# A change to a kernel

A Trainium2 kernel in raw Bass. Each change is traced through the code before it is run; then its result is given, and at the end why.

## The inputs

From the reference program:

~~~python
D_MODEL = 2048
BATCH = 1
SEQ = 256
DEPTH = 1
CHUNK = 64
WINDOW = 128
WINDOW_CHUNKS = WINDOW // CHUNK
ATTN_WIDTH = D_MODEL // 2
ATTN_HEAD_DIM = 64
ATTN_HEADS = ATTN_WIDTH // ATTN_HEAD_DIM
ATTN_KV_HEADS = max(1, ATTN_HEADS // 8)
ATTN_KV_WIDTH = ATTN_KV_HEADS * ATTN_HEAD_DIM
RET_WIDTH = D_MODEL - ATTN_WIDTH
RET_HEADS = 4
RET_HEAD_DIM = RET_WIDTH // RET_HEADS
D_MIX = ATTN_WIDTH + RET_WIDTH
D_FF = ((8 * D_MODEL // 3 + 255) // 256) * 256
ROPE_BASE = 10000.0
EPS = 1e-6
IN_SPLITS = (ATTN_WIDTH, ATTN_KV_WIDTH, ATTN_KV_WIDTH, RET_WIDTH, RET_WIDTH, RET_WIDTH, RET_WIDTH)
D_IN = sum(IN_SPLITS)
kernel_name = 'hybrid_swa_sink_retention_macaron'
_drawn_inputs = setup_inputs
def setup_inputs(seed: int = 0) -> dict:
    key = jax.random.key(seed)
    ks = jax.random.split(key, 16)
    def normal(k, shape, scale):
        return jax.random.normal(k, shape, jnp.float32) * scale
    return {
        'x': normal(ks[0], (BATCH, SEQ, D_MODEL), 1.0),
        'norm_ffn1_w': 1.0 + normal(ks[1], (DEPTH, D_MODEL), 0.02),
        'ffn1_w_gate': normal(ks[2], (DEPTH, D_MODEL, D_FF), D_MODEL ** -0.5),
        'ffn1_w_up': normal(ks[3], (DEPTH, D_MODEL, D_FF), D_MODEL ** -0.5),
        'ffn1_w_down': normal(ks[4], (DEPTH, D_FF, D_MODEL), D_FF ** -0.5),
        'norm_mix_w': 1.0 + normal(ks[5], (DEPTH, D_MODEL), 0.02),
        'w_in': normal(ks[6], (DEPTH, D_MODEL, D_IN), D_MODEL ** -0.5),
        'attn_sinks': normal(ks[7], (DEPTH, ATTN_HEADS), 1.0),
        'ret_gn_w': 1.0 + normal(ks[8], (DEPTH, RET_WIDTH), 0.02),
        'w_out': normal(ks[9], (DEPTH, D_MIX, D_MODEL), D_MIX ** -0.5),
        'norm_ffn2_w': 1.0 + normal(ks[10], (DEPTH, D_MODEL), 0.02),
        'ffn2_w_gate': normal(ks[11], (DEPTH, D_MODEL, D_FF), D_MODEL ** -0.5),
        'ffn2_w_up': normal(ks[12], (DEPTH, D_MODEL, D_FF), D_MODEL ** -0.5),
        'ffn2_w_down': normal(ks[13], (DEPTH, D_FF, D_MODEL), D_FF ** -0.5),
        'norm_final_w': 1.0 + normal(ks[14], (D_MODEL,), 0.02),
    }
def setup_inputs(seed=0):
    import zlib
    import numpy as np
    out = dict(_drawn_inputs(seed))
    spreads = {}
    factors = {'norm_ffn1_w': 5.322,
     'norm_mix_w': 3.399,
     'attn_sinks': 171.817,
     'ret_gn_w': 64.432,
     'norm_ffn2_w': 32.869,
     'norm_final_w': 21.64}
    for name, (base, spread) in spreads.items():
        noise = np.random.default_rng([zlib.crc32(name.encode()), seed]).standard_normal(out[name].shape)
        drawn = base * np.exp(spread * noise) if base else spread * noise
        out[name] = __import__('jax').numpy.asarray(drawn.astype(out[name].dtype))
    for name, factor in factors.items():
        out[name] = (out[name] * factor).astype(out[name].dtype)
    return out
~~~

## The kernel

This version passes the check below. Parts that the changes do not touch are left out, as marked.

~~~python
from contextlib import ExitStack
import numpy as np
import concourse.bass as bass
from concourse import mybir
P = 128
D = 2048
SEQ = 256
T = SEQ // P
KT = D // P
F = 5632
W = 512
NF = F // W
ND = D // W
D_IN = 5376
NI = 1 + D_IN // W
W_LAST = D_IN % W
CH = 64
HD = 64
KV = 2
QUAD = 4
NQ = 16 // QUAD
RH = 4
RD = 256
A_K, A_V, A_Q, R_Q, R_V, R_G = 0, 128, 256, 1280, 3328, 4352
EPS = 1e-6
RAW = 4
LEAD = 4
HALF = 2 * W
G_FFN = [0, 3 * NF + NI + 4]
G_IN = 3 * NF
G_OUT = G_IN + NI
HALVES = 8 * (G_FFN[1] + 3 * NF)
X_FFN = [2, 2 + 4 * NF + 8]
X_OUT = 2 + 4 * NF
FFN1, MIX, FFN2, FINAL = range(4)
PAIRS = KT // 2
LATE = 2
SQ = 32
TURNED = 8
EARLY = 4
SINGLE = 2 * EARLY
ALONE = 4
XT_PIECES = [(0, 1), (1, 2), (2, 4), (4, 6), (6, 8), (8, 10), (10, 12), (12, 16)]
XT_ON_ACT = 3
GATE_PIECES = [(0, 1), (1, 2), (2, 3), (3, 4), (4, 6), (6, 8), (8, 10), (10, 12), (12, 16)]
def piece_of(pieces, kt):
    return next(i for i, (a, b) in enumerate(pieces) if a <= kt < b)
def ends_slot(i):
    return GATE_PIECES[i][1] % 4 == 0
ALU = mybir.AluOpType
ACT = mybir.ActivationFunctionType
AX = mybir.AxisListType
# ... lines 53 to 55 left out
def build(nc, x_d, xT_d, g1, u1, d1, w_in, sinks_d, gn_d, w_out, g2, u2, d2, fw_d, ident_d, cos_d, sin_d,
          decay_d, out_d):
    ffn_w = [(g1, u1, d1), (g2, u2, d2)]
    with ExitStack() as ctx:
        def sb(name, shape, dt=F32, stack=ctx):
            return stack.enter_context(nc.sbuf_tensor(name, shape, dt))
        def sem(name):
            return ctx.enter_context(nc.semaphore(name))
# ... lines 64 to 90 left out
        w_hi = sb("w_hi", [P, LEAD, 2, W], F32R)
        w_lo = sb("w_lo", [P, LEAD, 2, W], F32R)
# ... lines 93 to 129 left out
        ps = ctx.enter_context(nc.psum_tensor("ps", [P, 8, W], F32))
        B_GATE, B_UP, B_DOWN = 0, 2, 4
# ... lines 132 to 150 left out
        xT_lo_ready = sem("xT_lo_ready")
# ... lines 152 to 154 left out
        rstd_ready = sem("rstd_ready")
# ... lines 156 to 209 left out
        def place(t, hh):
            return (hh % 2) * QUAD + t * 2 + hh // 2
        def x_bank(norm, p):
            return (0, 1, 2, 3, 4, 5, 2, 3)[p]
        def f32(ap):
            return ap.bitcast(F32)
        def rot_view(half, head):
            qk = proj[:, :, R_Q:R_V].rearrange("p t (q h d) -> p t q h d", q=2, h=RH)
            return qk[:, :, :, head, half * (RD // 2):(half + 1) * (RD // 2)]
        @block.sync
        def _(sp):
            def load(g, s, src, width=W):
                if not (isinstance(g, int) and g == 0):
                    sp.wait_ge(lo_ready, 8 * g + 2 * s - 6)
                dst = raw[:, s, :].rearrange("p (k c) -> p k c", k=4)[:, :, 0:width]
                sp.dma_start(dst, src).then_inc(raw_loaded[s], 16)
            def rows(w, r0, c0, width=W):
                return w[bass.ds(r0, 4 * P), bass.ds(c0, width)].rearrange("(k p) c -> p k c", p=P)
            def load_x(n):
                cols = slice(n * W, (n + 1) * W)
                sp.dma_start(x[:, :, cols], x_d.rearrange("(t p) c -> p t c", p=P)[:, :, cols]
                             ).then_inc(x_loaded[n], 16)
            def load_ffn_in(f, g, i, loaded=0):
                for part in range(2):
                    for s in range(4):
                        if 4 * part + s >= loaded:
                            load(g + part, s, rows(ffn_w[f][part], 4 * P * s, i * W))
                        if loaded and part == 1:
                            for n in {0: (0, 1), 1: (2,), 2: (3,)}.get(s, ()):
                                load_x(n)
            def load_ffn_down(f, g, i):
                for s in range(4):
                    load(g, s, rows(ffn_w[f][2], i * W, s * W))
            def load_ffn(f):
                load_ffn_in(f, G_FFN[f], 0, RAW * (f == 0))
# ... lines 245 to 257 left out
            def load_gate(i):
                kt0, kt1 = GATE_PIECES[i]
                s = kt0 // 4
                sp.dma_start(raw[:, s, (kt0 - 4 * s) * W:(kt1 - 4 * s) * W].rearrange("p (k c) -> p k c", k=kt1 - kt0),
                             g1[kt0 * P:kt1 * P, 0:W].rearrange("(k p) c -> p k c", p=P)
                             ).then_inc(raw_loaded[s] if ends_slot(i) else gate_piece_loaded[i], 16)
# ... lines 264 to 272 left out
            with sp.Fori(0, NI - 1) as b:
                for s in range(4):
                    load(b + G_IN, s, rows(w_in, 4 * P * s, b * W))
            for s in range(4):
                load(G_OUT - 1, s, rows(w_in, 4 * P * s, (NI - 1) * W, W_LAST), W_LAST)
            for part in range(2):
                for n in range(ND):
                    for u in range(2):
                        s = 2 * (n % 2) + u
                        load(G_OUT + 2 * part + n // 2, s, rows(w_out, D // 2 * part + 4 * P * u, n * W))
            load_ffn(1)
            ov = out_d.rearrange("(t p) c -> p t c", p=P)
            for n in range(ND):
                sp.wait_ge(first_out_ready, n + 1)
                sp.dma_start(ov[:, 0, n * W:(n + 1) * W], normed[:, 0, n * W:(n + 1) * W]).then_inc(stored, 16)
            for n in range(ND - 1):
                sp.wait_ge(dve_out_ready, n + 1)
                sp.dma_start(ov[:, 1, n * W:(n + 1) * W], normed[:, 1, n * W:(n + 1) * W]).then_inc(stored, 16)
            sp.wait_ge(stored, 16 * T * ND)
        @block.tensor
        def _(pe):
            def half(g, k, a_hi, a_lo, kt, bank, first, last, width=W):
                pe.wait_ge(lo_ready, 8 * g + (k + 1))
                for j in range(2):
                    for t in range(T):
                        out = ps[:, bank + t, 0:width]
                        xh, xl = (a[:, kt + j, t * P:(t + 1) * P] for a in (a_hi, a_lo))
                        wh, wl = (w[:, k % LEAD, j, 0:width] for w in (w_hi, w_lo))
                        pe.matmul(out, xh, wh, start=first and j == 0, stop=False)
                        pe.matmul(out, xh, wl, start=False, stop=False)
                        mm = pe.matmul(out, xl, wh, start=False, stop=last and j == 1)
                mm.then_inc(half_used, 1)
            def early_half(k):
                outs = [ps[:, B_GATE + t, :] for t in range(T)]
                for j in range(2):
                    kt = 2 * k + j
                    pe.wait_ge((even_hi_ready, hi_ready)[j], k + 1)
                    if kt == 0:
                        pe.wait_ge(first_xT_hi_ready, 1)
                    else:
                        pe.wait_ge((even_xT_hi_ready, xT_hi_ready)[j], k + j)
                    for t in range(T):
                        pe.matmul(outs[t], xT_hi[:, kt, t * P:(t + 1) * P], w_hi[:, k % LEAD, j, :],
                                  start=kt == 0, stop=False)
                    pe.wait_ge((even_lo_ready, lo_ready)[j], k + 1)
                    for t in range(T):
                        pe.matmul(outs[t], xT_hi[:, kt, t * P:(t + 1) * P], w_lo[:, k % LEAD, j, :],
                                  start=False, stop=False)
                    pe.wait_ge((even_xT_lo_ready, xT_lo_ready)[j], k + 1)
                    for t in range(T):
                        mm = pe.matmul(outs[t], xT_lo[:, kt, t * P:(t + 1) * P], w_hi[:, k % LEAD, j, :],
                                       start=False, stop=False)
                mm.then_inc(half_used, 1)
            def turn(bank, col, src):
                return pe.transpose(ps[0:src.shape[1], bank, col:col + P], src, ident[:])
            def turn_x(norm, p):
                n = p // 2
                if p % 2 == 0:
                    pe.wait_ge(x_added, {MIX: X_FFN[0] + 4 * (NF - 1), FFN2: X_OUT + 4}[norm] + n + 1)
                bank = x_bank(norm, p)
                if n == 3:
                    pe.wait_ge(xT_lo_ready, PAIRS * norm + p - 4 + 1)
                elif (norm, p) == (MIX, 0):
                    pe.wait_ge(silu_done, T * NF)
                elif (norm, p) == (MIX, 2):
                    pe.wait_ge(h_ready, T * NF)
                elif (norm, p) == (FFN2, 0):
                    pe.wait_ge(rkT_ready, RH)
                    pe.wait_ge(rqT_ready, RH)
                elif (norm, p) == (FFN2, 2):
                    pe.wait_ge(retT_lo_ready, RH)
                    pe.wait_ge(y_raw_ready, T * RH)
                for j in range(2):
                    for t in range(T):
                        kt = 2 * p + j
                        mm = turn(bank, j * SEQ + t * P, x[:, t, kt * P:(kt + 1) * P])
                mm.then_inc(xT_turned, 1)
            def wide(norm, g, bank):
                for k in range(8):
                    if norm == FFN1 and bank == B_GATE and k < EARLY:
                        early_half(k)
                        continue
                    if norm is not None and bank == B_GATE:
                        pe.wait_ge(xT_lo_ready, PAIRS * norm + k + 1)
                    half(g, k, xT_hi, xT_lo, 2 * k, bank, k == 0, k == 7)
                    if norm == FFN2 and bank == B_GATE and 2 <= k < 6:
                        turn_x(norm, k + 2)
            def turn_last_h(f):
                pe.wait_ge(h_ready, 2 * (NF * f + NF - 1) + 2)
                for b in range(2):
                    for j in range(2):
                        for t in range(T):
                            mm = turn(B_GATE + b, j * SEQ + t * P, h[:, t, (2 * b + j) * P:(2 * b + j + 1) * P])
                    mm.then_inc(hT_turned, 1)
            def down(f, g, i, last=False):
                pe.wait_ge(hT_lo_ready, 2 * (NF * f + i) + 2)
                for n in range(ND):
                    if n > 0:
                        pe.wait_ge(x_added, 4 * i + (X_FFN[f] + n - 1))
                    for u in range(2):
                        half(g, 2 * n + u, hT_hi, hT_lo, 2 * u, B_DOWN + 2 * (n % 2), u == 0, u == 1)
                    if last and n == 1:
                        turn_last_h(f)
            def last_down(f, g):
                i = NF - 1
                pe.wait_ge(hT_lo_ready, 2 * (NF * f + i) + 2)
                for n in range(ND if f == 0 else ND - LATE):
                    pe.wait_ge(x_added, 4 * i + (X_FFN[f] + n - 1))
                    bank = B_DOWN + 2 * (n % 2)
                    for u in range(2):
                        half(g, 2 * n + u, last_hT_hi, last_hT_lo, 2 * u, bank, u == 0, u == 1)
                    if f == 0 and n in (1, 2):
                        turn_x(MIX, 2 * n - 2)
                        turn_x(MIX, 2 * n - 1)
                if f == 0:
                    for p in range(4, PAIRS):
                        turn_x(MIX, p)
                    return
                for t in range(T):
                    for n in range(ND - LATE, ND):
                        if t == 0:
                            pe.wait_ge(x_added, 4 * i + (X_FFN[f] + n - 1))
                        for kt in range(4):
                            if t == 0 and kt % 2 == 0:
                                pe.wait_ge(lo_ready, 8 * g + 2 * n + kt // 2 + 1)
                            out = ps[:, B_DOWN + 2 * (n % 2) + t, :]
                            wh, wl = (w[:, (2 * n + kt // 2) % LEAD, kt % 2, :] for w in (w_hi, w_lo))
                            xh, xl = (a[:, kt, t * P:(t + 1) * P] for a in (last_hT_hi, last_hT_lo))
                            pe.matmul(out, xh, wh, start=kt == 0, stop=False)
                            pe.matmul(out, xh, wl, start=False, stop=False)
                            mm = pe.matmul(out, xl, wh, start=False, stop=kt == 3)
                        mm.then_inc(last_done, 1)
            def ffn(f):
                norm = (FFN1, FFN2)[f]
                wide(norm, G_FFN[f], B_GATE)
                wide(norm, G_FFN[f] + 1, B_UP)
                if f == 0:
                    pe.wait_ge(ident_loaded, 16)
                def step(i, last=False):
                    g = 3 * i + (G_FFN[f] - 1)
                    pe.wait_ge(silu_done, 2 * i + T * NF * f)
                    wide(None, g, B_GATE)
                    pe.wait_ge(h_ready, 2 * i + T * NF * f)
                    wide(None, g + 1, B_UP)
                    down(f, g + 2, i - 1, last)
                with pe.Fori(1, NF - 1) as i:
                    step(i)
                step(NF - 1, last=True)
                last_down(f, G_FFN[f] + 3 * NF - 1)
            def logits(quad):
                pe.wait_ge(kT_ready, 6)
                pe.wait_ge(qT_ready, quad)
                pe.wait_ge(kT_in_ready, quad)
                for t in range(T):
                    for pair in range(2):
                        for r in range(2):
                            for c in range(2):
                                n = CH if t == 0 and c == 0 else 2 * CH
                                c0 = (t * 2 + pair) * P
                                mm = pe.matmul(ps[c * CH:(c + 1) * CH, B_DOWN + 2 + r, c0:c0 + n],
                                               qT[r * HD:(r + 1) * HD, t, pair * P + c * CH:pair * P + (c + 1) * CH],
                                               kT[r * HD:(r + 1) * HD, t, c, 0:n], start=True, stop=True)
                mm.then_inc(logits_ready, 1)
            def weigh(quad):
                pe.wait_ge(probsT_ready, quad)
                pe.wait_ge(v_in_ready, quad)
                for t in range(T):
                    for c in range(2):
                        for r in range(2):
                            out = ps[r * HD:(r + 1) * HD, B_DOWN + 2, :].rearrange("p (k s) -> p k s", k=2)
                            heads = probsT_of[:, r * QUAD + t * 2:r * QUAD + t * 2 + 2, c * CH:(c + 1) * CH]
                            mm = pe.matmul(out[:, :, t * P + c * CH:t * P + (c + 1) * CH], v[:, t, c, :], heads,
                                           start=True, stop=True)
                mm.then_inc(pv_done, 1)
            def in_projection():
                def pair(i, quad=None):
                    for e in range(2):
                        pe.wait_ge(proj_ready, 2 * i + (e + 1))
                        for k in range(8):
                            if quad is None and e == 0:
                                pe.wait_ge(xT_lo_ready, PAIRS * MIX + k + 1)
                            if quad is not None and (e, k) == (0, 3):
                                pe.wait_ge(attT_lo_ready, quad)
                            half(2 * i + (G_IN + e), k, xT_hi, xT_lo, 2 * k, B_GATE + 2 * e, k == 0, k == 7)
                            if quad is None and (e, k) == (1, 2):
                                pe.wait_ge(proj_ready, 2 + 1)
                                for g in range(KV):
                                    for t in range(T):
                                        mm = turn(B_DOWN, (g * T + t) * P,
                                                  proj[:, t, A_K + g * HD:A_K + (g + 1) * HD])
                                mm.then_inc(k_turned, 1)
                            if quad is not None and (e, k) == (0, 1):
                                pe.wait_ge(kT_ready, 6)
                                pe.wait_ge(q_in_ready, quad)
                                for t in range(T):
                                    for two in range(2):
                                        mm = turn(B_DOWN, (t * 2 + two) * P, q_in[:, t, two * P:(two + 1) * P])
                                mm.then_inc(q_turned, 1)
                            if quad is not None and (e, k) == (0, 3):
                                logits(quad)
                            if quad is not None and (e, k) == (1, 5):
                                weigh(quad)
                pair(0)
                with pe.Fori(1, NQ + 1) as quad:
                    pair(quad, quad)
                pe.wait_ge(proj_ready, 2 + NI - 2)
                for k in range(8):
                    half(G_OUT - 1, k, xT_hi, xT_lo, 2 * k, B_GATE, k == 0, k == 7, W_LAST)
            def retention_start(hd):
                pe.wait_ge(rot, 6 * (hd + 1))
                pe.wait_ge(proj_ready, 2 + NI)
                if hd:
                    pe.wait_ge(rqT_ready, hd)
                    pe.wait_ge(rkT_ready, hd)
                for qk in range(2):
                    for dt in range(2):
                        for t in range(T):
                            c0 = R_Q + qk * RH * RD + hd * RD + dt * P
                            mm = turn(B_GATE + qk, dt * SEQ + t * P, proj[:, t, c0:c0 + P])
                mm.then_inc(rqk_turned, 1)
            def retention_scores(hd):
                pe.wait_ge(rqT_ready, hd + 1)
                pe.wait_ge(rkT_ready, hd + 1)
                if hd:
                    pe.wait_ge(retT_lo_ready, hd)
                for m in range(T):
                    for dt in range(2):
                        mm = pe.matmul(ps[:, B_UP, 2 * P * m:2 * P * m + SEQ - m * P], rkT[:, dt, m * P:(m + 1) * P],
                                       rqT[:, dt, m * P:SEQ], start=dt == 0, stop=dt == 1)
                mm.then_inc(scores_done, 1)
            def retention_out(hd):
                pe.wait_ge(scores_ready, hd + 1)
                if hd:
                    pe.wait_ge(y_raw_ready, T * hd)
                for t in range(T):
                    for m in range(t + 1):
                        c0 = 2 * P * m + (t - m) * P
                        mm = pe.matmul(ps[:, B_UP + 1, t * RD:(t + 1) * RD], scores[:, c0:c0 + P],
                                       proj[:, m, R_V + hd * RD:R_V + (hd + 1) * RD], start=m == 0, stop=m == t)
                mm.then_inc(ret_done, 1)
            def retention_turn(hd):
                pe.wait_ge(y_ready, hd + 1)
                for k2 in range(2):
                    for t in range(T):
                        mm = turn(B_UP, k2 * SEQ + t * P, y[:, t, k2 * P:(k2 + 1) * P])
                mm.then_inc(y_turned, 1)
            def warm_up(products):
                for _ in range(products):
                    pe.matmul(ps[:, 0, :], junk[:, 0, 0:P], junk[:, 0, :], start=True, stop=True)
# ... lines 522 to 553 left out
        def _(act):
            def gate_wait(kt):
                i = piece_of(GATE_PIECES, kt)
                act.wait_ge(raw_loaded[kt // 4] if ends_slot(i) else gate_piece_loaded[i], 16)
            def split_single(kt):
                gate_wait(kt)
                act.activation(w_hi[:, kt // 2, kt % 2, :], raw[:, kt // 4, (kt % 4) * W:(kt % 4 + 1) * W],
                               ACT.Copy).then_inc((even_hi_ready, hi_ready)[kt % 2], 1)
            def xT_single(kt):
                act.wait_ge(xT_loaded[piece_of(XT_PIECES, kt)], 16)
                if kt == 1:
                    act.wait_ge(xT_loaded[0], 16)
                act.activation(xT_hi[:, kt, :], xT_raw[:, kt, :], ACT.Copy,
                               scale=norms_raw[:, kt:kt + 1]).then_inc((even_xT_hi_ready, xT_hi_ready)[kt % 2], 1)
            def split(g, k):
                g, k = g + k // 8, k % 8
                s = k // 2
                if isinstance(g, int) and g == 0:
                    if k >= LEAD:
                        act.wait_ge(half_used, k + 1 - LEAD)
                    gate_wait(2 * k)
                else:
                    act.wait_ge(half_used, 8 * g + (k + 1 - LEAD))
                    if k % 2 == 0:
                        act.wait_ge(raw_loaded[s], 16 * g + 16)
                dst = w_hi[:, k % LEAD, :, :].rearrange("p k c -> p (k c)")
                act.activation(dst, raw[:, s, (k % 2) * HALF:(k % 2 + 1) * HALF], ACT.Copy).then_inc(hi_ready, 1)
            def position(g, k):
                if not (isinstance(g, int) and 8 * g + k + LEAD >= HALVES):
                    split(g, k + LEAD)
            def xT(norm, p):
                if norm == FFN1:
                    act.wait_ge(xT_loaded[piece_of(XT_PIECES, 2 * p)], 16)
                else:
                    act.wait_ge(xT_turned, PAIRS * (norm - MIX) + p + 1)
                for j in range(2):
                    kt = 2 * p + j
                    src = xT_raw[:, kt, :] if norm == FFN1 else ps[:, x_bank(norm, p), j * SEQ:(j + 1) * SEQ]
                    weight = norms_raw[:, kt:kt + 1] if norm == FFN1 else norms[:, norm, kt:kt + 1]
                    a = act.activation(xT_hi[:, kt, :], src, ACT.Copy, scale=weight)
                a.then_inc(xT_hi_ready, 1)
            def square(norm, n, t, count):
                if count > 1:
                    act.wait_ge(sq_ready, count - 1)
                act.activation(junk[:, count % 2, :], x[:, t, n * W:(n + 1) * W], ACT.Square,
                               accum_out=sq[:, norm, t, n:n + 1]).then_inc(sq_ready, 1)
            def squares(norm, n):
                if norm == FFN1:
                    act.wait_ge(x_loaded[n], 16)
                else:
                    act.wait_ge(x_added, {MIX: X_FFN[0] + 4 * (NF - 1), FFN2: X_OUT + 4,
                                          FINAL: X_FFN[1] + 4 * (NF - 1)}[norm] + n + 1)
                for t in range(T):
                    square(norm, n, t, T * (ND * norm + n) + t)
            def silu(f, g, i):
                act.wait_ge(half_used, 8 * g + 8)
                for t in range(T):
                    if not (isinstance(i, int) and f == 0):
                        act.wait_ge(h_ready, 2 * i + (T * NF * f + t - 1))
                    act.activation(sg[:, t, :], ps[:, B_GATE + t, :], ACT.Silu,
                                   scale=rstd[:, (FFN1, FFN2)[f], t:t + 1]).then_inc(silu_done, 1)
            def hT(f, i, dst=hT_hi, bank=B_DOWN):
                for b in range(2):
                    act.wait_ge(hT_turned, 2 * i + (T * NF * f + b + 1))
                    act.activation(dst[:, 2 * b:2 * b + 2, :].rearrange("p k s -> p (k s)"), ps[:, bank + b, :],
                                   ACT.Copy).then_inc(hT_hi_ready, 1)
            def ffn(f):
                g0 = G_FFN[f]
                norm = (FFN1, FFN2)[f]
                for k in range(16):
                    if 1 <= k < 5:
                        xT(norm, k + 3)
                    position(g0, k)
                    if f == 0 and 8 <= k < 12:
                        squares(norm, k - 8)
                    if f == 1 and 6 <= k < 8:
                        squares(norm, k - 4)
                    if k == (13 if f == 0 else 9):
                        act.wait_ge(rstd_ready, (FFN1, FFN2)[f] + 1)
                        silu(f, g0, 0)
                def step(i, last=False):
                    g = 3 * i + (g0 - 1)
                    for k in range(24):
                        position(g, k)
                        if k == 7:
                            silu(f, g, i)
                        if k == TURNED + 1:
                            hT(f, i - 1)
                        if last and k == 19:
                            hT(f, i, last_hT_hi, B_GATE)
                with act.Fori(1, NF - 1) as i:
                    step(i)
                step(NF - 1, last=True)
                g = g0 + 3 * NF - 1
                for k in range(8):
                    position(g, k)
                    if f == 0:
                        if k in (3, 5):
                            xT(MIX, k - 3)
                            xT(MIX, k - 2)
                            squares(MIX, (k - 3) // 2)
                        if k == 7:
                            for p in range(4, PAIRS):
                                xT(MIX, p)
                            for n in (2, 3):
                                squares(MIX, n)
                    elif k in (2, 3):
                        squares(FINAL, k - 2)
            def proj_out(b, bank, width=W):
                act.wait_ge(half_used, 8 * b + (8 * G_IN + 8))
                for t in range(T):
                    a = act.activation(proj[:, t, bass.ds(b * W, width)], ps[:, bank + t, 0:width], ACT.Copy,
                                       scale=rstd[:, MIX, t:t + 1])
                a.then_inc(proj_ready, 1)
            def in_pair(i, j=None):
                for k in range(16):
                    position(2 * i + G_IN, k)
                    if k == 7:
                        proj_out(2 * i, B_GATE)
                    if k == 15:
                        proj_out(2 * i + 1, B_UP)
                    if j is None:
                        continue
                    if k == 1:
                        act.wait_ge(q_turned, j + 1)
                        act.activation(qT, ps[:, B_DOWN, :].rearrange("p (t c) -> p t c", t=T),
                                       ACT.Copy).then_inc(qT_ready, 1)
                    if k == 4:
                        act.wait_ge(neg_m_ready, j + 1)
                        for t in range(T):
                            for hh in range(QUAD):
                                c = place(t, hh)
                                c0 = (t * 2 + hh // 2) * P
                                a = act.activation(probs_of[:, c, :], ps[:, B_DOWN + 2 + hh % 2, c0:c0 + P], ACT.Exp, bias=neg_m[:, c:c + 1], scale=HD ** -0.5,
                                                   accum_out=den[:, c:c + 1])
                        a.then_inc(probs_ready, 1)
                        act.wait_ge(sink_m_ready, j + 1)
                        act.activation(sink_e[:], sink_m[:], ACT.Exp).then_inc(sink_e_ready, 1)
                    if k == 14:
                        act.wait_ge(pv_done, j + 1)
                        act.activation(attT_hi[:, bass.ds(2 * j, 2), :], ps[:, B_DOWN + 2, :].rearrange(
                            "p (k s) -> p k s", k=2), ACT.Copy).then_inc(attT_hi_ready, 1)
            for n in range(XT_ON_ACT):
                kt0, kt1 = XT_PIECES[n]
                c0 = 3 * KT + kt0 * SEQ if n else 0
                act.dma_start(head[:, c0:3 * KT + kt1 * SEQ],
                              xT_d[:, c0:3 * KT + kt1 * SEQ]).then_inc(xT_loaded[n], 16)
            act.sem_inc(proj_ready, 2)
            act.wait_ge(zeros_ready, 1)
            act.activation(warm[:], junk[:, 0, 0:2], ACT.Copy)
            split_single(0)
            for kt in range(1, SINGLE):
                split_single(kt)
                xT_single(kt)
            act.wait_ge(norms_ready, 1)
            ffn(0)
            act.wait_ge(rstd_ready, MIX + 1)
            in_pair(0)
            with act.Fori(0, NQ) as j:
                in_pair(j + 1, j)
            for k in range(8):
                position(G_OUT - 1, k)
            proj_out(NI - 1, B_GATE, W_LAST)
            for q in range(32):
                if q % 4 == 1 and 5 <= q <= 17:
                    hd = q // 4 - 1
                    act.wait_ge(y_turned, hd + 1)
                    for k2 in range(2):
                        a = act.activation(xT_hi[:, 8 + 2 * hd + k2, :], ps[:, B_UP, k2 * SEQ:(k2 + 1) * SEQ],
                                           ACT.Copy, scale=gn_w[:, 2 * hd + k2:2 * hd + k2 + 1])
                    a.then_inc(retT_hi_ready, 1)
                position(G_OUT, q)
                if q % 4 == 0 and q < 16:
                    hd = q // 4
                    act.wait_ge(rqk_turned, hd + 1)
                    act.activation(rqT.rearrange("p k s -> p (k s)"), ps[:, B_GATE, :],
                                   ACT.Copy).then_inc(rqT_ready, 1)
                    gate = proj[:, :, R_G + hd * RD:R_G + (hd + 1) * RD]
# ... lines 732 to 743 left out
                if q in (22, 26):
                    for p in range(2):
                        xT(FFN2, (q - 22) // 2 + p)
                    squares(FFN2, (q - 22) // 4)
            ffn(1)
            def scale_first(n):
                yb = normed[:, 0, n * W:(n + 1) * W]
                act.activation(yb, yb, ACT.Copy, scale=rstd[:, FINAL, 0:1]).then_inc(first_out_ready, 1)
            def late_square(t, i):
                act.wait_ge(x_final, LATE * t + i + 1)
                square(FINAL, ND - LATE + i, t, T * (ND * FINAL + ND - LATE) + LATE * t + i)
            for i in range(LATE):
                late_square(0, i)
            act.wait_ge(rstd_ready, FINAL + 1)
            act.wait_ge(x_weighted, T * (ND - LATE) + LATE)
            for n in range(ND):
                scale_first(n)
                if n % 2:
                    late_square(1, n // 2)
            act.wait_ge(rstd_ready, FINAL + T)
            act.wait_ge(x_weighted, T * ND)
            yb = normed[:, 1, (ND - 1) * W:D]
# ... lines 766 to 769 left out
        def _(dve):
            def split(g, k):
                g, k = g + k // 8, k % 8
                dve.wait_ge(hi_ready, 8 * g + (k + 1))
                flat = "p k c -> p (k c)"
                dve.tensor_tensor(w_lo[:, k % LEAD, :, :].rearrange(flat),
                                  raw[:, k // 2, (k % 2) * HALF:(k % 2 + 1) * HALF],
                                  f32(w_hi[:, k % LEAD, :, :].rearrange(flat)), ALU.subtract).then_inc(lo_ready, 1)
            def position(g, k):
                if not (isinstance(g, int) and 8 * g + k + LEAD >= HALVES):
                    split(g, k + LEAD)
            def split_single(kt):
                dve.wait_ge((even_hi_ready, hi_ready)[kt % 2], kt // 2 + 1)
                dve.tensor_tensor(w_lo[:, kt // 2, kt % 2, :], raw[:, kt // 4, (kt % 4) * W:(kt % 4 + 1) * W],
                                  f32(w_hi[:, kt // 2, kt % 2, :]),
                                  ALU.subtract).then_inc((even_lo_ready, lo_ready)[kt % 2], 1)
            def first_xT_hi():
                dve.wait_ge(xT_loaded[0], 16)
                dve.tensor_scalar(xT_hi[:, 0, :], xT_raw[:, 0, :], norms_raw[:, 0:1], None,
                                  ALU.mult).then_inc(first_xT_hi_ready, 1)
            def xT_lo_single(kt):
                if kt == 0:
                    dve.wait_ge(first_xT_hi_ready, 1)
                else:
                    dve.wait_ge((even_xT_hi_ready, xT_hi_ready)[kt % 2], kt // 2 + kt % 2)
                dve.scalar_tensor_tensor(out=xT_lo[:, kt, :], in0=xT_raw[:, kt, :], scalar=norms_raw[:, kt:kt + 1],
                                         in1=f32(xT_hi[:, kt, :]), op0=ALU.mult, op1=ALU.subtract
                                         ).then_inc((even_xT_lo_ready, xT_lo_ready)[kt % 2], 1)
            def xT(norm, p):
                dve.wait_ge(xT_hi_ready, PAIRS * norm + p + 1)
                for j in range(2):
                    kt = 2 * p + j
                    src = xT_raw[:, kt, :] if norm == FFN1 else ps[:, x_bank(norm, p), j * SEQ:(j + 1) * SEQ]
                    weight = norms_raw[:, kt:kt + 1] if norm == FFN1 else norms[:, norm, kt:kt + 1]
                    a = dve.scalar_tensor_tensor(out=xT_lo[:, kt, :], in0=src,
                                                 scalar=weight, in1=f32(xT_hi[:, kt, :]),
                                                 op0=ALU.mult, op1=ALU.subtract)
                a.then_inc(xT_lo_ready, 1)
            def mean_square(norm, t0=0, t1=T):
                done = T * ND * norm + (T * ND if norm != FINAL else T * (ND - LATE) + LATE * t1)
                dve.wait_ge(sq_ready, done)
                dve.tensor_reduce(ms[:, norm, t0:t1], sq[:, norm, t0:t1, :], AX.X, ALU.add).then_inc(ms_added, 1)
                dve.wait_ge(ms_added, norm + t0 + 1)
                dve.tensor_scalar(ms_eps[:, norm, t0:t1], ms[:, norm, t0:t1], 1.0 / D, EPS, ALU.mult,
                                  ALU.add).then_inc(ms_ready, 1)
            def gated(f, g, i):
                dve.wait_ge(half_used, 8 * g + 16)
                for t in range(T):
                    dve.wait_ge(silu_done, 2 * i + (T * NF * f + t + 1))
                    if not (isinstance(i, int) and f == 0) and t == 0:
                        dve.wait_ge(hT_turned, 2 * i + T * NF * f)
                    dve.scalar_tensor_tensor(out=h[:, t, :], in0=ps[:, B_UP + t, :],
                                             scalar=rstd[:, (FFN1, FFN2)[f], t:t + 1], in1=sg[:, t, :],
                                             op0=ALU.mult, op1=ALU.mult).then_inc(h_ready, 1)
            def turn_h(f, i, part):
# ... lines 825 to 834 left out
                if part == TURNED - 1:
                    m.then_inc(hT_turned, 2)
            def hT(f, i, hi=hT_hi, lo=hT_lo, bank=B_DOWN):
                for b in range(2):
                    dve.wait_ge(hT_hi_ready, 2 * i + (T * NF * f + b + 1))
                    dve.tensor_tensor(lo[:, 2 * b:2 * b + 2, :].rearrange("p k s -> p (k s)"), ps[:, bank + b, :],
                                      f32(hi[:, 2 * b:2 * b + 2, :].rearrange("p k s -> p (k s)")),
                                      ALU.subtract).then_inc(hT_lo_ready, 1)
            def add(g, k, n, scale):
                dve.wait_ge(half_used, 8 * g + (k + 1))
                for t in range(T):
                    xb = x[:, t, n * W:(n + 1) * W]
                    a = dve.scalar_tensor_tensor(out=xb, in0=ps[:, B_DOWN + 2 * (n % 2) + t, :], scalar=scale,
                                                 in1=xb, op0=ALU.mult, op1=ALU.add)
                a.then_inc(x_added, 1)
            def ffn(f):
                g0 = G_FFN[f]
                for k in range(16):
                    if 1 <= k < 5:
                        xT((FFN1, FFN2)[f], k + 3)
                    position(g0, k)
                    if k == (12 if f == 0 else 8):
                        mean_square((FFN1, FFN2)[f])
                    if k == 15:
                        dve.wait_ge(rstd_ready, (FFN1, FFN2)[f] + 1)
                        gated(f, g0, 0)
                def step(i, last=False):
                    g = 3 * i + (g0 - 1)
                    for k in range(24):
                        position(g, k)
                        if k < TURNED:
                            turn_h(f, i - 1, k)
                        if k == TURNED + 1:
                            hT(f, i - 1)
                        if k == 15:
                            gated(f, g, i)
                        if k >= 16 and k % 2:
                            add(g, k, (k - 16) // 2, 0.5)
                        if last and k == 19:
                            hT(f, i, last_hT_hi, last_hT_lo, B_GATE)
                with dve.Fori(1, NF - 1) as i:
                    step(i)
                step(NF - 1, last=True)
                g = g0 + 3 * NF - 1
                if f == 1:
                    dve.wait_ge(fw_loaded, 16)
                for k in range(8 if f == 0 else 2 * (ND - LATE)):
                    late = k == (7 if f == 0 else 3)
                    if not late:
                        position(g, k)
                    if k % 2:
                        add(g, k, k // 2, 0.5)
                    if late and f == 1:
                        position(g, k)
                    if f == 1 and k % 2:
                        for t in range(T):
                            weigh_final(t, k // 2)
                    if f == 0 and k in (3, 5):
                        xT(MIX, k - 3)
                        xT(MIX, k - 2)
                    if f == 0 and k == 7:
                        xT(MIX, 4)
                        xT(MIX, 5)
                        position(g, k)
                        xT(MIX, 6)
                        xT(MIX, 7)
                        mean_square(MIX)
            def weigh_final(t, n):
                cols = slice(n * W, (n + 1) * W)
                if t == 0 and n < ND - LATE:
                    dve.wait_ge(x_added, X_FFN[1] + 4 * (NF - 1) + n + 1)
                dve.tensor_tensor(normed[:, t, cols], x[:, t, cols], final_w[:, cols],
                                  ALU.mult).then_inc(x_weighted, 1)
            def turn_probs(b0, b1):
                for b in range(b0, b1):
                    d, c = b // 4, b % 4
                    m = dve.transpose(probsT_of[d * SQ:(d + 1) * SQ, :, c * SQ:(c + 1) * SQ],
                                      probs_of[c * SQ:(c + 1) * SQ, :, d * SQ:(d + 1) * SQ])
                return m
            def in_pair(i, j=None):
                for k in range(16):
                    position(2 * i + G_IN, k)
                    if j is None and k == 11:
                        dve.wait_ge(k_turned, 1)
                        dve.wait_ge(kT_zeroed, 1)
                        turned = ps[0:HD, B_DOWN, :].rearrange("p (g t c) -> p g t c", g=KV, t=T)
                        for r in range(2):
                            to = kT_all[r * HD:(r + 1) * HD]
                            dve.tensor_copy(to[:, :, :, 1, :], turned).then_inc(kT_ready, 1)
                            dve.tensor_copy(to[:, :, :, 0, 0:CH], turned[:, :, :, 0:CH]).then_inc(kT_ready, 1)
                            dve.tensor_copy(to[:, :, 1, 0, CH:2 * CH],
                                            turned[:, :, 0, CH:2 * CH]).then_inc(kT_ready, 1)
                    if j is None:
                        continue
                    if k == 3:
                        dve.wait_ge(logits_ready, j + 1)
                        first = ps[0:CH, B_DOWN + 2:B_DOWN + 4, 0:2 * P].rearrange("p r (h c) -> p r h c", h=2)
                        dve.memset(first[:, :, :, CH:2 * CH], -3.0e38).then_inc(soft, 1)
                        dve.wait_ge(soft, 4 * j + 1)
                        dve.tensor_reduce(lmax[:], ps[:, B_DOWN + 2:B_DOWN + 4, :].rearrange(
                            "p t (h c) -> p (t h) c", h=QUAD), AX.X, ALU.max).then_inc(soft, 1)
                        dve.wait_ge(soft, 4 * j + 2)
                        dve.scalar_tensor_tensor(out=neg_m[:], in0=lmax[:], scalar=-HD ** -0.5,
                                                 in1=neg_sinks[:, bass.ds(8 * j, 8)], op0=ALU.mult,
                                                 op1=ALU.min).then_inc(neg_m_ready, 1)
                        dve.wait_ge(neg_m_ready, j + 1)
                        dve.tensor_tensor(sink_m[:], sinks[:, bass.ds(8 * j, 8)], neg_m[:],
                                          ALU.add).then_inc(sink_m_ready, 1)
                    if k == 6:
                        dve.wait_ge(sink_e_ready, j + 1)
                        dve.tensor_tensor(den2[:], den[:], sink_e[:], ALU.add).then_inc(soft, 1)
                        dve.wait_ge(soft, 4 * j + 3)
                        dve.reciprocal(rden[:], den2[:]).then_inc(soft, 1)
                        dve.wait_ge(probs_ready, j + 1)
                        dve.wait_ge(soft, 4 * j + 4)
                        dve.tensor_tensor(probs_of, probs_of, rden[:].unsqueeze(2).to_broadcast([P, T * QUAD, P]),
                                          ALU.mult).then_inc(probs_scaled, 1)
                    if k == 7:
                        dve.wait_ge(probs_scaled, j + 1)
                    if 7 <= k < 12:
                        m = turn_probs(*((0, 4), (4, 8), (8, 11), (11, 14), (14, 16))[k - 7])
                    if k == 11:
                        m.then_inc(probsT_ready, 1)
                    if k == 14:
                        dve.wait_ge(attT_hi_ready, j + 1)
                        dve.tensor_tensor(attT_lo[:, bass.ds(2 * j, 2), :],
                                          ps[:, B_DOWN + 2, :].rearrange("p (k s) -> p k s", k=2),
                                          f32(attT_hi[:, bass.ds(2 * j, 2), :]),
                                          ALU.subtract).then_inc(attT_lo_ready, 1)
# ... lines 964 to 972 left out
            dve.wait_ge(mix_consts, 16 * 5)
            dve.tensor_scalar(neg_sinks[:], sinks[:], -1.0, None, ALU.mult).then_inc(neg_sinks_ready, 1)
            in_pair(0)
            dve.wait_ge(neg_sinks_ready, 1)
# ... lines 977 to 1022 left out
            for t in range(T):
# ... lines 1024 to 1031 left out
                mean_square(FINAL, t, t + 1)
            dve.wait_ge(rstd_ready, FINAL + T)
            dve.wait_ge(x_weighted, T * ND)
            for n in range(ND - 1):
                yb = normed[:, 1, n * W:(n + 1) * W]
                dve.tensor_scalar(yb, yb, rstd[:, FINAL, 1:2], None, ALU.mult).then_inc(dve_out_ready, 1)
        @block.gpsimd
        def _(pool):
            def rsqrt_of_norm(norm, t0=0, t1=T):
                pool.wait_ge(ms_ready, norm + t0 + 1)
                pool.tensor_tensor(rstd[:, norm, t0:t1], ms_eps[:, norm, t0:t1], minus_half[:, t0:t1],
                                   ALU.pow).then_inc(rstd_ready, 1)
            def stage(j):
                again = not isinstance(j, int)
# ... lines 1046 to 1076 left out
            def rsqrt_of_head(hd):
                pool.wait_ge(mv_ready, T * (hd + 1))
                pool.tensor_scalar(var_eps[:, hd, :], mv[:, hd, :, 1], EPS, None, ALU.add).then_inc(var_eps_ready, 1)
                pool.wait_ge(var_eps_ready, hd + 1)
                pool.tensor_tensor(gn_rstd[:, hd, :], var_eps[:, hd, :], minus_half[:], ALU.pow).then_inc(gn_ready, 1)
# ... lines 1082 to 1086 left out
            rsqrt_of_norm(MIX)
            pool.wait_ge(rstd_ready, MIX + 1)
            pool.memset(kT_all[:, :, 0, 0, CH:2 * CH], 0.0).then_inc(kT_zeroed, 1)
            pool.wait_ge(kT_zeroed, 1)
            pool.memset(v_all[CH:P, :, 0, 0, :], 0.0).then_inc(v_ready, 1)
            pool.wait_ge(proj_ready, 2 + 1)
            pool.wait_ge(v_ready, 1)
            vals = proj[:, :, A_V:A_Q].rearrange("p t (g d) -> p g t d", g=KV)
            pool.tensor_copy(v_all[:, :, :, 1, :], vals).then_inc(v_ready, 1)
            pool.wait_ge(v_ready, 2)
            pool.tensor_copy(v_all[0:CH, :, :, 0, :], vals[0:CH]).then_inc(v_ready, 1)
            pool.wait_ge(v_ready, 3)
            pool.tensor_copy(v_all[CH:P, :, 1, 0, :], vals[CH:P, :, 0, :]).then_inc(v_ready, 1)
            pool.wait_ge(v_ready, 4)
            stage(0)
# ... lines 1102 to 1114 left out
def constants():
    inv = np.float32(10000.0) ** (-np.arange(0, RD, 2, dtype=np.float32) / np.float32(RD))
    ang = np.arange(SEQ, dtype=np.float32)[:, None] * inv.astype(np.float32)[None, :]
    by_token = [f(ang).astype(np.float32).reshape(T, P, RD // 2).transpose(1, 0, 2) for f in (np.cos, np.sin)]
    log_gamma = np.log(1.0 - 2.0 ** (-5.0 - np.arange(RH, dtype=np.float64)))
    n = np.arange(SEQ)
    dist = n[None, :] - n[:, None]
    full = np.where(dist >= 0, np.exp(log_gamma[:, None, None] * np.maximum(dist, 0)), 0.0) * RD ** -0.5
    tiles = np.concatenate([full[:, 0:P, :], full[:, P:SEQ, P:SEQ]], axis=2)
    return {"ident": np.eye(P, dtype=np.float32), "cos": by_token[0], "sin": by_token[1],
            "decay": tiles.transpose(1, 0, 2).astype(np.float32)}
def kernel(**inputs):
# ... lines 1127 to 1129 left out
    def by_feature(w, n):
        return w.reshape(n, P).T
# ... lines 1132 to 1148 left out
    for name, arr in arrays.items():
        arr = np.ascontiguousarray(arr)
        feed[f"in_{name}"] = arr
        args.append(nc.dram_tensor(f"in_{name}", arr.shape, mybir.dt.from_np(arr.dtype), kind="ExternalInput").ap())
    out = nc.dram_tensor("out", (SEQ, D), F32, kind="ExternalOutput").ap()
# ... lines 1154 to 1157 left out
~~~

## The check

Each version is built for the chip and then run in the instruction-level simulator with its race detector on. The run must end, and the outputs must be finite and agree with the reference within bounds. A version can fail by a data race, a semaphore race, a deadlock, NaN or inf, wrong values, a read of memory that it has not written, or a refusal by the build. The simulator fills memory that was never written with NaN and refuses most reads of bytes that still belong to an earlier tile.

## Change 1, to the kernel above

~~~diff
--- before.py
+++ after.py
@@ -294,13 +294,15 @@
             def half(g, k, a_hi, a_lo, kt, bank, first, last, width=W):
                 pe.wait_ge(lo_ready, 8 * g + (k + 1))
                 for j in range(2):
-                    for t in range(T):
-                        out = ps[:, bank + t, 0:width]
-                        xh, xl = (a[:, kt + j, t * P:(t + 1) * P] for a in (a_hi, a_lo))
-                        wh, wl = (w[:, k % LEAD, j, 0:width] for w in (w_hi, w_lo))
-                        pe.matmul(out, xh, wh, start=first and j == 0, stop=False)
-                        pe.matmul(out, xh, wl, start=False, stop=False)
-                        mm = pe.matmul(out, xl, wh, start=False, stop=last and j == 1)
+                    for a, w in ((a_hi, w_hi), (a_hi, w_lo), (a_lo, w_hi)):
+                        for turn_about in range(2):
+                            for r in range(2):
+                                t = (r + turn_about) % 2
+                                rows = slice(r * CH, (r + 1) * CH)
+                                mm = pe.matmul(ps[:, bank + t, 0:width], a[rows, kt + j, t * P:(t + 1) * P],
+                                               w[rows, k % LEAD, j, 0:width],
+                                               start=first and j == 0 and a is a_hi and w is w_hi and not turn_about,
+                                               stop=last and j == 1 and a is a_lo and turn_about == 1)
                 mm.then_inc(half_used, 1)
             def early_half(k):
                 outs = [ps[:, B_GATE + t, :] for t in range(T)]
~~~

### Trace

1. Only one hunk, inside `half(...)` of the tensor block.
 - Before: per `j`, per `t`, three products with 128 contraction rows (hi·hi, hi·lo, lo·hi) into `ps[:, bank + t, 0:width]`.
 - After: per `j`, per operand pair, per `turn_about`, per `r`, one product with 64 contraction rows `rows = slice(r * CH, (r + 1) * CH)`, with `t = (r + turn_about) % 2`.
 - Buffers touched in the calls shown: `xT_hi`/`xT_lo` or the `hT` pairs, `w_hi`, `w_lo`, banks `bank` and `bank + 1`. The wait on `lo_ready` and the increment of `half_used` keep their text. No allocation and no new semaphore.

2. Loops by hand for `half(g, 0, xT_hi, xT_lo, 0, B_UP, True, False)`, where `B_UP` is 2. For `j = 0` and the pair (`a_hi`, `w_hi`) the issue order is:
 - M0: `turn_about` 0, `r` 0, `t` 0: rows 0-63 into bank 2, start.
 - M1: `turn_about` 0, `r` 1, `t` 1: rows 64-127 into bank 3, start.
 - M2: `turn_about` 1, `r` 0, `t` 1: rows 0-63 into bank 3.
 - M3: `turn_about` 1, `r` 1, `t` 0: rows 64-127 into bank 2.
 The pair (`a_hi`, `w_lo`) then gives M4: rows 0-63 into bank 2, M5: rows 64-127 into bank 3, M6: rows 0-63 into bank 3, M7: rows 64-127 into bank 2. A half issues 2 · 3 · 4 = 24 matmuls where it issued 12.

3. Are the sums still complete? For bank 2 and one pair, M0 contributes rows 0-63 and M3 rows 64-127; for bank 3, M1 contributes rows 64-127 and M2 rows 0-63. Both halves of the contraction reach each token tile, for each of three pairs and each `j`. The arithmetic is the same apart from the order of fp32 additions, so the sum itself is sound.

4. Are the start flags right? `first and j == 0 and a is a_hi and w is w_hi and not turn_about` is true for M0 and M1 only, one per bank, each being the first matmul issued into its bank. M2 and M3 accumulate. Each start covers all 128 output partitions and `width` columns, so the bits are cleared and set over the whole output. The identity tests compare the same Python objects that the tuple was built from: `a_hi` against `a_hi`, `w_hi` against `w_hi`. In `down`, `hT_hi` and `hT_lo` are likewise distinct handles. Flags hold for `k = 0`, for a middle `k` (`first` False, all accumulate), and for the last.

5. Is the stop flag right? At `k == 7`, `j == 1`, pair (`a_lo`, `w_hi`), `turn_about == 1`, both `r` values set it, one per bank, and these are the last writes of each bank. In `down` with `u == 1` the same happens. That condition closes cleanly.

6. Operand legality. `a[rows, kt + j, t * P:(t + 1) * P]` is 64 partitions by 128 columns and `w[rows, k % LEAD, j, 0:width]` is 64 partitions by up to 512 columns. Both operands start at partition 0 or 64, together. `logits` already slices `qT[r * HD:(r + 1) * HD, ...]` against `kT[r * HD:(r + 1) * HD, ...]` at the same starts, although with smaller outputs. The output is at most 512 fp32 columns, 2048 bytes, exactly one bank. The last projection uses `W_LAST` = 5376 % 512 = 256. No index exceeds the tensors, and `rows` inside the tensor block does not shadow anything this block uses.

7. Readiness of the inputs. `pe.wait_ge(lo_ready, 8 * g + (k + 1))` stands before all 24 products. `lo_ready` is raised by the vector split, which itself waited for `hi_ready`, so both weight pieces exist on all 128 partitions. The waits for `xT_lo_ready` and `hT_lo_ready` remain in the callers. Nothing new is read: two 64-row slices cover the former 128 rows.

8. Completion. `mm.then_inc(half_used, 1)` now hangs on M23, rows 64-127 into `bank`. The matmul before it, M22, writes `bank + 1` from rows 0-63. The Trainium skill's page "TensorE: Matmul & The Clock Gate" states that MATMULs start and complete in program order even when tiles run concurrently, so one increment on the last is enough for the vector and scalar readers. The `half_used` count stays one per half, so `8 * g + ...` waits are unaffected; no deadlock or semaphore race follows.

9. Program order of starts and ends does not mean that one ends before the next starts. Do two matmuls that can overlap share a bank? Rows 0-63 and rows 64-127 are different row tiles, and that same page says matmuls in distinct row groups run concurrently, with starts about 4 ns apart. M1 (rows 64-127) and M2 (rows 0-63) are adjacent and both write bank 3, all four quadrants. M3 (rows 64-127) and M4 (rows 0-63) are adjacent and both write bank 2. M5 and M6 repeat it for bank 3. The alternation keeps apart only the neighbours within one `turn_about` value, such as M0/M1 and M2/M3; every boundary between two `turn_about` values or two pairs has the clash.

10. Does anything order M1 before M2? Between them there is no wait and no increment; the only `wait_ge` is at the head of `half` and the only `then_inc` at its end. "PSUM — Partial Sum Buffer" of the Trainium skill says that different row tiles may not access the same bank at the same time, that the hardware does not arbitrate, and that two TensorE writes from different row tiles of one tiling mode into one bank × quadrant raise `PSUM_COLLISION` at 4 or more fp32 columns; here there are 512 or 256. It leaves the synchronisation to software, and queue order alone does not supply it.

11. A contrast in the unchanged code: `logits` writes to `ps[c * CH:(c + 1) * CH, B_DOWN + 2 + r, ...]`, so row tile `r` always has its own bank, 6 or 7. The two row tiles there never meet in one bank. `half` has only two banks for two token tiles and sends both row tiles into each, so the separation is lost.

12. Where it is met first. In `ffn(0)`, `wide(FFN1, ..., B_GATE)` uses `early_half` for `k < 4`, which keeps whole-array products. The first changed half is `k = 4` with bank 0 and `first` False; its M1 and M2 both write bank 1. It recurs in every later `half`, so the clash is not schedule-dependent: nothing in the program orders the pair.

13. Weighing. Sums, flags, indices, readiness and semaphore counts hold. The remaining fault is unordered writes from two row tiles into one PSUM bank, present from the first changed half. A build refusal of 64-row fp32r operands is less likely, and finite wrong values would come only if the bank conflict went unreported. The forecast is a data race in the form of a PSUM bank conflict between neighbouring matmuls M1 and M2.

Verdict before the run: it fails with a data race (chance of passing: 13 in 100).

### Result

The version failed with a data race.

~~~text
PsumBankConflict: PSUM bank conflict (core 0): PE WRITE(ps) and the earlier PE WRITE(ps) both use PSUM bank 1, partitions 0-31, and nothing orders them: the earlier instruction is PE instruction #58 and engine PE is only synchronized with PE instructions through #20. PSUM collision: two Tensor Engine matmuls from different row tiles (stationary operands at SBUF partitions 64 and 0, tiling mode 64x128) write the same PSUM bank quadrant (partitions 0-127 and 0-127) without ordering. The PE array runs different row tiles of one tiling mode concurrently; on trn2 this is NRT error 1004 (PSUM_COLLISION) at 4 or more fp32 columns per matmul and silently wrong sums at 1-2 columns.
Prior Instruction I-504 :  PE Matmult out=[dt.float32@ps_set+512:[[4096, 128], [1, 512]]] in=[dt.float32r@w_hi_set+262144:[[4096, 64], [1, 512]], dt.float32r@xT_hi_set+264320:[[4096, 64], [1, 128]]] start_tensor_calc=False stop_tensor_calc=False tile_size=(64, 128) tile_position=(64, 0) 
Current Instruction I-505 :  PE Matmult out=[dt.float32@ps_set+512:[[4096, 128], [1, 512]]] in=[dt.float32r@w_hi_set:[[4096, 64], [1, 512]], dt.float32r@xT_hi_set+2176:[[4096, 64], [1, 128]]] start_tensor_calc=False stop_tensor_calc=False tile_size=(64, 128) tile_position=(0, 0) 
~~~

## Trying a fix

Steps 9 and 10 found this fault: the stationary operands at SBUF partitions 64 and 0 are M1 and M2, both writing bank 1, with engine PE synchronized only through #20 while the earlier write is #58. A repair that keeps both row tiles writing each bank must order every swap of row tiles, also where one half follows another.

~~~diff
--- before.py
+++ after.py
@@ -154,4 +154,5 @@
         ms_ready = sem("ms_ready")
         rstd_ready = sem("rstd_ready")
+        rows_swapped = sem("rows_swapped")
         half_const = sem("half_const")
         silu_done = sem("silu_done")
@@ -294,9 +295,12 @@
             def half(g, k, a_hi, a_lo, kt, bank, first, last, width=W):
                 pe.wait_ge(lo_ready, 8 * g + (k + 1))
-                for j in range(2):
-                    for a, w in ((a_hi, w_hi), (a_hi, w_lo), (a_lo, w_hi)):
-                        for turn_about in range(2):
+                for turn_about in range(2):
+                    if turn_about:
+                        mm.then_inc(rows_swapped, 1)
+                        pe.wait_ge(rows_swapped, 8 * g + (k + 1 - EARLY))
+                    for j in range(2):
+                        for a, w in ((a_hi, w_hi), (a_hi, w_lo), (a_lo, w_hi)):
                             for r in range(2):
-                                t = (r + turn_about) % 2
+                                t = (r + turn_about + k) % 2
                                 rows = slice(r * CH, (r + 1) * CH)
                                 mm = pe.matmul(ps[:, bank + t, 0:width], a[rows, kt + j, t * P:(t + 1) * P],
~~~

Each row tile now keeps one bank through 12 products, and a completion wait precedes the single swap. Adding k to t makes the next half begin with the mapping that the previous one ended with, so no swap crosses a half. Start and stop still fall once per bank. The risk is the new count: 8 * g + (k + 1 - EARLY) needs the left-out output projection to call half once per position, in order; otherwise it can deadlock. That seems likely to hold. Chance of passing: 84 in 100.

The patched version passed the check.

The run confirms the order and the count of `rows_swapped`, which rested on a guess about left-out lines; the patched version was not run on a chip. The patch cures the fault and keeps the 64-row products. It gives up overlap across the swap. "Each row tile now keeps one bank through 12 products" does not hold within a half: there each row tile issues 6 products before the swap and 6 after it. The 12 holds only from one swap to the next, across two consecutive halves that use the same pair of banks.

## Why change 1 failed

The rule that decides the case is in the message and on the Trainium skill's PSUM page: different row tiles of one tiling mode must not write one bank of the same quadrant at once, and software has to order them. Before the change, the full 128-row operands of `half` left no row tiles to clash. A chip would be harmed too: the skill page gives `PSUM_COLLISION` (1004) at 4 or more fp32 columns, and these have 512. That was not run on a chip.

The trace in hindsight. The forecast was right. Steps 9 and 10 decided it, and they hold. Step 12 also placed the first clash at `k = 4` in bank 1, as the message does. The result settles the doubt in step 13 about a build refusal of 64-row operands: both matmuls were emitted with `tile_size=(64, 128)`, and the patched version, which keeps such operands, passed. The declarations of `xT_hi`, `xT_lo`, `hT_hi` and `hT_lo` are in left-out lines, so the distinct handles in step 4 and the bounds in step 6 are not fully shown; the verdict does not rest on them.

To carry over. When a matmul is split along its contraction rows into row tiles, list the row tile, the PSUM bank and the quadrants of every matmul in issue order. Two matmuls of different row tiles of one tiling mode that write one bank in the same quadrant, adjacent or not, need an ordering that the TensorE queue does not give.
